# A change to a kernel

A Trainium2 kernel in raw Bass. Each change is traced through the code before it is run; then its result is given, and at the end why.

## The inputs

From the reference program:

~~~python
D_MODEL = 1024
BATCH = 1
SEQ = 512
DEPTH = 2
GRID_W = 64
CTX_LEN = 256
N_EVEN = (DEPTH + 1) // 2
N_ODD = DEPTH // 2
MLA_HEADS = 8
MLA_Q_RANK = 384
MLA_KV_RANK = 256
MLA_NOPE = 64
MLA_ROPE = 32
MLA_V = 64
MLA_QK = MLA_NOPE + MLA_ROPE
GQA_HEADS = 8
GQA_KV_HEADS = 2
GQA_DIM = 64
EVEN_SPLITS = (MLA_Q_RANK, MLA_KV_RANK, MLA_ROPE, GQA_HEADS * GQA_DIM,
               GQA_KV_HEADS * GQA_DIM, GQA_KV_HEADS * GQA_DIM)
EVEN_IN = sum(EVEN_SPLITS)
EVEN_MIX = MLA_HEADS * MLA_V + GQA_HEADS * GQA_DIM
MLSTM_HEADS = 8
MLSTM_QK = 64
MLSTM_V = 128
MLSTM_CONV = 3
MLSTM_CHUNK = 64
ODD_SPLITS = (2 * MLSTM_HEADS * MLSTM_QK, MLSTM_HEADS * MLSTM_V, MLSTM_HEADS * MLSTM_V, 4 * MLSTM_HEADS)
ODD_IN = sum(ODD_SPLITS)
D_FF = 2816
FFN_CONV = 3
Q_BLOCK = 128
ROPE_THETA = 10000.0
EPS = 1e-6
HEAD_DIM = 64
ATTN_HEADS = 8
KV_HEADS = 2
Q_PER_KV = ATTN_HEADS // KV_HEADS
ATTN_WIDTH = ATTN_HEADS * HEAD_DIM
KV_WIDTH = KV_HEADS * HEAD_DIM
WINDOW = 128
BLOCK = 128
def setup_inputs(seed=0):
    out = dict(first_inputs(seed))
    for name, value in second_inputs(seed + 1).items():
        if name != "x":
            out[name + "_2"] = value
    return out
def setup_inputs(seed=0):
    import zlib
    import numpy as np
    out = dict(_drawn_inputs(seed))
    spreads = {}
    factors = {'norm1_g': 4.199,
     'norm2_g': 2.668,
     'ffn_conv_b': 8.0,
     'mla_qa_g': 8.0,
     'mla_w_qb': 2.957,
     'mla_kva_g': 8.0,
     'mla_q_g': 8.0,
     'mla_k_g': 8.0,
     'gqa_q_g': 8.0,
     'gqa_k_g': 8.0,
     'ml_conv_b': 40.434,
     'ml_out_g': 6.998,
     'b_mod_2': 3.332,
     'g_post_2': 8.046,
     'sink_2': 24.367,
     'conv_b_2': 8.0}
    for name, (base, spread) in spreads.items():
        noise = np.random.default_rng([zlib.crc32(name.encode()), seed]).standard_normal(out[name].shape)
        drawn = base * np.exp(spread * noise) if base else spread * noise
        out[name] = __import__('jax').numpy.asarray(drawn.astype(out[name].dtype))
    for name, factor in factors.items():
        out[name] = (out[name] * factor).astype(out[name].dtype)
    return out
~~~

## The kernel

This version passes the check below. Parts that the changes do not touch are left out, as marked.

~~~python
from contextlib import ExitStack
import numpy as np
import concourse.bass as bass
from concourse import mybir
F32 = mybir.dt.float32
F32R = mybir.dt.float32r
ALU = mybir.AluOpType
AF = mybir.ActivationFunctionType
AX = mybir.AxisListType.X
P = 128
D = 1024
KD = D // P
CTX, LAT = 256, 512
TOK = CTX + LAT
HEADS = 8
FF = 2816
# ... lines 17 to 24 stand in the diff
AHEAD = 3
POOL_LO = (1, 3, 5)
# ... lines 27 to 39 left out
NO_PRODUCT = ("ada", "mod", "modsum")
class Job:
    def __init__(self, kind, src, layer, k, cols, row=0, **more):
        self.kind, self.src, self.layer, self.k, self.cols, self.row = kind, src, layer, k, cols, row
        self.m = sum(c[1] for c in cols)
        self.t0 = more.pop("t0", 0)
        self.t1 = more.pop("t1", TOK)
        self.more = more
# ... lines 48 to 53 stand in the diff
    return [(c, 8), (c + 16, 8), (None, 16), (c + 8, 8), (c + 24, 8), (None, 16)]
def turned_by_pe(j):
    return j.kind == "qk" and j.src == "w_in_2" and j.layer == 1
def stream(jobs):
    return ("jobs", jobs)
# ... lines 59 to 61 left out
def mod_jobs(src, layer, blk, groups, first=0):
    return [Job("mod", src, layer, 2, [(c * 4 * P, 4 * P)], row=q * 2 * P, blk=blk, group=c, q=q)
            for c in range(first, groups) for q in range(4)]
def with_mods(main, extra):
    out, extra, due = [], list(extra), []
    for i, j in enumerate(main):
        out.append(j)
        for d in due:
# ... lines 70 to 76 stand in the diff
            if b.more["q"] == 3:
                due.append([3, Job("modsum", b.src, b.layer, 0, [], blk=b.more["blk"], group=b.more["group"])])
    assert not extra
    return out + [d[1] for d in due]
def mixed(main, extra, per=1, every=1, ahead=False):
    out, extra = [], list(extra)
    for i, j in enumerate(main):
# ... lines 84 to 86 left out
        out.append(j)
        if not ahead and i % every == every - 1:
# ... lines 89 to 96 stand in the diff
        for i in range(a, b):
# ... lines 98 to 108 stand in the diff
    ph.append(("cvec",))
    ph.append(stream(ada_jobs("ada_w", 0, 0, 0, 16)))
    ph.append(("norm", dict(id="a1", t0=0, g="norm1", gl=0, blk=0, shift=0, scale=8)))
    even = [Job("krope", "att_w_in", 0, KD, [(None, 64)] + halves_in_quadrants(640))]
    even += [Job("keep", "att_w_in", 0, KD, [(i * P, P)], dst="CQ", at=i) for i in range(3)]
# ... lines 114 to 116 left out
    base = 672
# ... lines 118 to 123 left out
    even = [Job("qk", "mla_w_qb", 0, 3, [(h * 96, 64)] + halves_in_quadrants(h * 96 + 64), dst="MQ", at=h, g="mq_g", norm="ONES", dim=96,
                rope="M", rhs="hid") for h in range(HEADS)]
    even += [Job("kh", "mla_w_kvb", 0, 2, [(h * P, 64), (None, 64)], at=h, rhs="hid", lo=3) for h in range(HEADS)]
    even += [Job("tokmaj", "mla_w_kvb", 0, 2, [(2 * i * P + 64, 64), ((2 * i + 1) * P + 64, 64)], dst="VM",
                 at=i, width=512, rhs="hid", lo=3) for i in range(4)]
# ... lines 129 to 136 stand in the diff
    odd = [Job("gates", "ml_w_in", 0, KD, [c for d in range(2) for s in range(2)
                                           for c in [(3072 + 16 * d + 8 * r + s + 2 * i, 1) for i in range(4)] + [(None, 28)]],
               which=r) for r in range(2)]
    odd += [Job("mlqk", "ml_w_in", 0, KD, [(i * P, P)], i=i, t0=CTX if i < 4 else 0) for i in range(8)]
    odd += [Job("tokmaj", "ml_w_in", 0, KD, [(D + i * P, P)], dst="MV", at=i, width=D, rhs="h") for i in range(8)]
    odd += [Job("osig", "ml_w_in", 0, KD, [(2 * D + i * P, P)], i=i, t0=CTX) for i in range(8)]
# ... lines 143 to 149 stand in the diff
    for l in range(2):
        t0 = 0 if l == 0 else CTX
        ph.append(("norm", dict(id=f"s{l}", t0=0, g="pre_g", gl=l, blk=2 + l, shift=0, scale=8)))
        s = [Job("qk", "w_in_2", l, KD, halves_apart(j * 64) + halves_apart((j + 4) * 64), dst="SQT", at=j, scale=0.125, rope="G",
# ... lines 154 to 168 left out
        rows = [(h * 64, 64) for j in range(4) for h in (j, j + 4)] + [(768, 256), (512, 256)]
# ... lines 170 to 175 left out
def staged(js):
    out, mains, seen, group = [], [], set(), None
    def emit(stage, j):
        if (stage, j) not in seen:
# ... lines 180 to 182 left out
        if j.kind not in NO_PRODUCT and mains and summed(mains[-1]):
# ... lines 184 to 192 left out
        if j.kind in ("ada", "modsum"):
# ... lines 194 to 206 left out
    late, products = [], [j for j in js if j.kind not in ("mod", "modsum")]
    for stage, j in out:
        late.append((stage, j))
        if stage == 0:
            if j.kind in ("mod", "modsum"):
                continue
            i = products.index(j)
            late += [(3 + d, products[i - 1 - d]) for d in range(2) if i > d and products[i - 1 - d].sq]
    return late + [(3 + d, products[-1 - e]) for e, d in ((0, 0), (1, 1), (0, 1)) if products[-1 - e].sq]
def numbered():
# ... lines 217 to 231 stand in the diff
                    mods += 1
                    continue
                j.n = n
# ... lines 235 to 241 stand in the diff
    return [(0, 0, LAT)] if t0 else [(0, CTX, TOK), (1, 0, CTX)]
def segs(t0):
# ... lines 244 to 250 left out
class Engine:
# ... lines 252 to 255 left out
    def wait_ge(self, sem, value):
        if value > self.seen.get(id(sem), 0):
            self.eng.wait_ge(sem, value)
            self.seen[id(sem)] = value
    def own(self):
        return self.steps.sems[self.name], self.count
    def mark(self, *key):
        self.count += 1
        self.also(*key)
        return self.steps.sems[self.name], 1
    def also(self, *key):
        if key:
            self.steps.at[key] = (self.name, self.count)
def build_program(nc, dram, step):
    phases, jobs = numbered()
# ... lines 271 to 273 left out
    LATE_SPLITS = (13, 14, 15)
    ctx = ExitStack()
    base = 16512
# ... lines 277 to 279 left out
    X = sb("X", [P, KD, TOK], 0)
# ... lines 281 to 287 left out
    T = [sb(f"T{i}", [P, TOK], 173 + 3 * i)[:, :] for i in range(6)]
# ... lines 289 to 309 left out
    CQ = sb("CQ", [P, 3, TOK], 140)
    CKV = sb("CKV", [P, 2, TOK], 149)
# ... lines 312 to 357 left out
    pairs = [ctx.enter_context(nc.psum_tensor(f"pair{i}", [P, D], F32)) for i in range(3)]
# ... lines 359 to 361 left out
    step.sems = {n: sem(n) for n in ("pe_done", "act_done", "dve_done", "pool_done")}
# ... lines 363 to 374 left out
    ringed = [j for j in jobs if j.kind != "mod"]
# ... lines 376 to 387 left out
    def attn_pairs(which):
# ... lines 389 to 407 left out
        else:
            l = int(which[3])
            t0 = 0 if l == 0 else CTX
            for qt in range(t0 // P, 6):
# ... lines 412 to 415 left out
                ks, mask = [], None
# ... lines 417 to 443 left out
        nc.scalar.activation(dst, src, AF.Ln, bias=EPSC[0:n, :], scale=1.0 / dim).then_inc(*act.mark(*(key + ("ln",))))
        act.wait_ge(*act.own())
        nc.scalar.activation(dst, dst, AF.Exp, scale=-0.5).then_inc(*act.mark(*(key)))
# ... lines 447 to 684 left out
    def gate_rows_dve(dve, V, part):
        TT, STT, TS = V.tensor_tensor, V.scalar_tensor_tensor, V.tensor_scalar
# ... lines 687 to 729 left out
    def gate_columns_dve(dve, V, part):
        if part == 0:
            dve.wait_ge(*step("wcols"))
            rows = gate_rows(pairs[2][:, 0:TOK], 6)
# ... lines 734 to 740 left out
    def mlstm_dve(dve, V):
        TT, STT, TS = V.tensor_tensor, V.scalar_tensor_tensor, V.tensor_scalar
        dve.wait_ge(*step("rb"))
        V.tensor_copy(RB, side[1][:, 0:32]).then_inc(*dve.mark("rbread"))
        def weights(i):
# ... lines 746 to 775 left out
        def mix(h):
# ... lines 777 to 794 left out
            for j in range(4):
                hx = HX[:, h, j * P:j * P + P]
                dve.wait_ge(*step("back", h, j))
                STT(hx, out_psum(0, j)[:, 0:P], rec[:, j:j + 1], hx, ALU.mult, ALU.add).then_inc(*dve.mark("mixed", h, j))
# ... lines 799 to 806 left out
        def gate(h):
            dve.wait_ge(*step("mt", h))
            STT(OS[:, h, :], side[1][:, :], par("out_g", h), OS[:, h, :], ALU.mult, ALU.mult).then_inc(*dve.mark("hmul", h))
        def low(h):
            dve.wait_ge(*step("hhi", h))
            dve.wait_ge(*step("mt", h))
            TT(LL[:, h, :], OS[:, h, :], LH[:, h, :].bitcast(F32), ALU.subtract).then_inc(*dve.mark("hmix", h))
# ... lines 814 to 827 left out
    def _(eng):
# ... lines 829 to 831 left out
        mm = nc.tensor.matmul
        state = {"hready": [], "first": False, "columns": False, "low": False, "late": None}
# ... lines 834 to 840 stand in the diff
                key = j.more["blk"], j.more["group"]
                take("side1")
# ... lines 843 to 846 left out
                        ins = mm(side[1][32 * k:32 * k + 32, 0:2 * P], ONES[:, 0:32], ACC[:, key[1] % 2, v, half * 2 * P:half * 2 * P + 2 * P],
                                 start=True, stop=True, tile_position=(0, 32 * k))
# ... lines 849 to 855 stand in the diff
                if j.more["q"] == 0:
                    pe.wait_ge(*step("cvec", 0))
                    take("side1")
                pe.wait_ge(w_loaded[s], 16 * (j.n // NRING + 1))
# ... lines 860 to 866 left out
            if j.pair is None:
# ... lines 868 to 874 stand in the diff
            lo = j.more.get("lo", 0)
            if src == "hid":
                rh, rl = DH, DL
            elif src == "hl":
                rh, rl = LH, LL
            else:
                rh, rl = HH, HL
# ... lines 882 to 888 stand in the diff
                    mm(out[0:j.m, c:e], wh[k], b, start=False, stop=False)
                    ins = mm(out[0:j.m, c:e], wl[k], a, start=False, stop=k == j.k - 1)
            if last:
                ins.then_inc(*pe.mark("mm", j.n))
                free[pr] = [("psum_read", j.n)]
        def pe_wait_rhs(j, src, k, a, b):
            if src == "hid" and j.kind == "addx":
                pe.wait_ge(*step("hid", j.layer, j.more["step"][2], k))
# ... lines 897 to 904 left out
        def sums(sq, ones, n, rows, key, wait):
# ... lines 906 to 911 left out
        def sums_of(s, first, last, key):
            mm(sum_psum(s), ONES, first, start=True, stop=False)
            mm(sum_psum(s), ONES, last, start=False, stop=True).then_inc(*pe.mark(*key))
        def sums_of_columns(s, a, b):
            for k in range(KD):
                pe.wait_ge(*step("nsq", "s1", s, k))
# ... lines 918 to 926 left out
        def norm_sums(q):
            take(2)
            pe.wait_ge(*step("nacc", q["id"], KD - 2))
            for s, a, b in lat_first(q["t0"]):
                pe.wait_ge(*step("nsq", q["id"], s, KD - 1))
                sums_of(s, T[2][:, a:b], T[1][:, a:b], ("nss", q["id"], s))
            free[2] = [("nrstd", q["id"], s, "ln") for s, a, b in lat_first(q["t0"])]
        def part_sums(q, s):
            a, b = (CTX, TOK) if s == 0 else (0, CTX)
            take(2)
            pe.wait_ge(*step("nacc", q["id"], KD - 2, s))
            pe.wait_ge(*step("nsq", q["id"], s, KD - 1))
            sums_of(s, T[2][:, a:b], T[1][:, a:b], ("nss", q["id"], s))
            free[2] = [("nrstd", q["id"], s, "ln")]
        for p in phases:
            if p[0] == "cvec":
                pe.wait_ge(consts_loaded, 16 * 4)
            elif p[0] == "jobs":
                js = p[1]
# ... lines 946 to 950 left out
                for stage, j in staged(js):
# ... lines 952 to 956 left out
                    elif stage == 0 and normed and j is held[1]:
# ... lines 958 to 969 stand in the diff
                        if state["low"] and j.kind != "ada":
# ... lines 971 to 1030 left out
            elif p[0] == "attn":
# ... lines 1032 to 1040 left out
                def scores(p):
# ... lines 1042 to 1048 left out
                    last = [None, None]
# ... lines 1050 to 1175 left out
    def _(eng):
        act = Engine(eng, "act_done", step)
        A = nc.scalar.activation
        nsplit = [0]
        def split():
            if nsplit[0] == len(ringed):
                return
            j = ringed[nsplit[0]]
            nsplit[0] += 1
            if j.kind == "ada":
                return
            act.wait_ge(w_loaded[j.n % NRING], 16 * (j.n // NRING + 1))
            c = j.k * j.m
            act.wait_ge(*act.own())
            nc.scalar.copy(WH[:, j.n % NRING, 0:c], RAW[:, j.n % NRING, 0:c]).then_inc(*act.mark("hi", j.n))
        def epilogue(j, pr):
# ... lines 1192 to 1277 left out
            elif j.kind == "gates":
                act.wait_ge(*step("mm", j.n))
                r = m["which"]
                rows = pairs[pr][:, 0:TOK]
                if r == 0:
                    act.wait_ge(*act.own())
                    A(GR[:, 0, :], rows, AF.Identity, bias=par("gate_i")).then_inc(*act.mark("psum_read", j.n))
                else:
                    act.wait_ge(*act.own())
                    A(GR[:, 1, :], rows, AF.Identity, bias=par("gate_f")).then_inc(*act.mark("psum_read", j.n))
# ... lines 1288 to 1300 left out
            elif j.kind == "yout":
# ... lines 1302 to 1305 left out
                A(T[i % 2][:, 0:n], ps, AF.Square).then_inc(*act.mark("ysq", j.layer, i))
                if i == KD - 1:
                    act.also("psq", j.layer)
# ... lines 1309 to 1320 stand in the diff
                act.wait_ge(*step("nacc", q["id"], k - 2))
            if k < KD - 1:
                if col:
                    act.wait_ge(*step("xcol", col.n))
                A(T[k % 2 if k else 2][:, 0:n], X[:, k, q["t0"]:TOK], AF.Square).then_inc(*act.mark("nsq", q["id"], k))
                return
            for s, a, b in lat_first(q["t0"]):
                if col and not (s and col.t0):
                    act.wait_ge(*step("xcol", col.n, s))
                A(T[1][:, a:b], X[:, k, q["t0"] + a:q["t0"] + b], AF.Square).then_inc(*act.mark("nsq", q["id"], s, k))
        def features_high(q, s, a, b, ks):
            t0 = q["t0"]
            for k in ks:
                t = norm_temp(q, s, k, a, b)
                act.wait_ge(*step("nmul", q["id"], s, k))
                dst = t if k in POOL_LO else HH[:, k, t0 + a:t0 + b]
                A(dst, t, AF.Identity, bias=modv(q["blk"], q["shift"] + k, s)).then_inc(*act.mark())
                if k in POOL_LO:
                    act.wait_ge(*act.own())
                    nc.scalar.copy(HH[:, k, t0 + a:t0 + b], t).then_inc(*act.mark())
                act.also("nhi", q["id"], s, k)
        def turn_halves(j):
# ... lines 1343 to 1345 left out
            if m["dst"] in ("GK", "SK") or m["at"]:
                act.wait_ge(*step("roped", [x.n for x in ringed if x.kind == "qk" and x.n < j.n][-1]))
# ... lines 1348 to 1368 left out
        def squares_of_columns(s, a, b):
            for k in range(KD):
                act.wait_ge(*step("xfin", 0, s, k))
                A(SQC[:, k, :] if s else YB[:, k, a:b], X[:, k, a:b], AF.Square).then_inc(*act.mark("nsq", "s1", s, k))
        def mlsilu(i):
# ... lines 1374 to 1377 left out
            else:
                act.wait_ge(*act.own())
# ... lines 1380 to 1385 stand in the diff
                act.wait_ge(*step("dve_end", pi))
            if p[0] == "cvec":
# ... lines 1388 to 1391 left out
                for _ in range(AHEAD):
                    split()
            elif p[0] == "jobs":
# ... lines 1395 to 1407 stand in the diff
                        if late_context(j) == 3:
                            features_high(LAST_NORM, 1, 0, CTX, range(4, KD))
# ... lines 1410 to 1422 left out
                    if stage == 3:
                        q, k = j.sq
                        if j.kind == "addx":
                            if j.src == "ffn_w_down" and k == 0:
                                act.wait_ge(*step("hidr", j.layer, FT - 1))
# ... lines 1428 to 1550 left out
            elif p[0] == "reload":
                act.wait_ge(*step("xctx_free"))
                act.wait_ge(*step("nmul", "b1", 1, KD - 1))
                act.eng.dma_start(X[:, :, 0:CTX], dram["ctx2"]).then_inc(ctx_reloaded, 16)
    @block.vector
    def _(eng):
        dve = Engine(eng, "dve_done", step)
        V = nc.vector
# ... lines 1559 to 1564 stand in the diff
            j = ringed[nsplit[0]]
            nsplit[0] += 1
            if j.kind == "ada":
                return
            dve.wait_ge(*step("hi", j.n))
            c = j.k * j.m
            dve.wait_ge(*dve.own())
            TT(WL[:, j.n % NRING, 0:c], RAW[:, j.n % NRING, 0:c], WH[:, j.n % NRING, 0:c].bitcast(F32), ALU.subtract).then_inc(*dve.mark("lo", j.n))
# ... lines 1573 to 1578 left out
        def sink_parts():
            c = PARAMS["sink"]
            left = PAR[:, c:c + 2 * HEADS]
            for n in range(2):
                V.tensor_copy(SINKR[:, n, 0:2 * HEADS], left).then_inc(*dve.mark())
                dve.wait_ge(*dve.own())
                TT(SINKF[:, n, 0:2 * HEADS], left, SINKR[:, n, 0:2 * HEADS].bitcast(F32), ALU.subtract).then_inc(*dve.mark())
# ... lines 1586 to 1589 left out
            STT(SINKF[:, 3, 0:2 * HEADS], SINKR[:, 1, 0:2 * HEADS].bitcast(F32), IDENT[:, 1:2], SINKF[:, 2, 0:2 * HEADS], ALU.mult, ALU.add).then_inc(*dve.mark())
            dve.wait_ge(*dve.own())
            V.memset(SINKF[:, 3, 2 * HEADS:2 * HEADS + 2], 0.0).then_inc(*dve.mark())
            STT(SINKR[:, 3, 0:2 * HEADS], SINKF[:, 1, 0:2 * HEADS], IDENT[:, 2:3], SINKF[:, 3, 0:2 * HEADS], ALU.mult, ALU.add).then_inc(*dve.mark())
            dve.wait_ge(*dve.own())
            V.tensor_copy(SINKR[:, 3, 2 * HEADS:2 * HEADS + 2], SINKF[:, 3, 2 * HEADS:2 * HEADS + 2]).then_inc(*dve.mark("sinks"))
        def taps(dst, ps, t0, w0, w2, key):
            for a, b in conv_halves(t0):
                dve.wait_ge(*dve.own())
                STT(dst[:, a + 1:b], ps[:, a:b - 1], w0, dst[:, a + 1:b], ALU.mult, ALU.add).then_inc(*dve.mark())
                dve.wait_ge(*dve.own())
                STT(dst[:, a:b - 1], ps[:, a + 1:b], w2, dst[:, a:b - 1], ALU.mult, ALU.add).then_inc(*dve.mark())
            dve.also(*key)
        def epilogue(j, pr):
# ... lines 1604 to 1628 left out
            elif j.kind == "addx" and "part" in m:
                dve.wait_ge(*step("mm", j.n))
                x = X[:, m["col"], j.t0:j.t1]
                STT(x, pairs[pr][:, 0:j.t1 - j.t0], modv(m["blk"], m["gate"] + m["col"], m["part"]), x, ALU.mult, ALU.add).then_inc(*dve.mark("psum_read", j.n))
            elif j.kind == "addx":
                dve.wait_ge(*step("mm", j.n))
                for s, a, b in lat_first(j.t0):
                    x = X[:, m["col"], j.t0 + a:j.t0 + b]
                    STT(x, pairs[pr][:, a:b], modv(m["blk"], m["gate"] + m["col"], s), x, ALU.mult, ALU.add).then_inc(*dve.mark("xcol", j.n, s))
# ... lines 1638 to 1643 left out
            elif j.kind == "cc":
# ... lines 1645 to 1648 left out
                TT(CV[:, i, 0:n], CV[:, i, 0:n], ps, ALU.mult).then_inc(*dve.mark("psum_read", j.n))
                w = [par("sc_w", (l * 3 + t) * 2 + i) for t in range(3)]
                dve.wait_ge(*dve.own())
                TS(Y[:, i, 0:n], CV[:, i, 0:n], w[1], par("sc_b", l * 2 + i), ALU.mult, ALU.add).then_inc(*dve.mark())
                taps(Y[:, i, :], CV[:, i, :], j.t0, w[0], w[2], ("yconv", l, i))
            elif j.kind == "bc":
                dve.wait_ge(*step("mm", j.n))
                dve.wait_ge(*dve.own())
                TT(Y[:, m["at"], 0:n], Y[:, m["at"], 0:n], ps, ALU.mult).then_inc(*dve.mark("psum_read", j.n))
                dve.also("ymul", j.layer, m["at"])
            elif j.kind == "gc":
                dve.wait_ge(*step("psum_read", j.n))
                dve.wait_ge(*dve.own())
                TT(Y[:, m["at"], 0:n], Y[:, m["at"], 0:n], T[m["at"]][:, 0:n], ALU.mult).then_inc(*dve.mark("ydone", j.layer, m["at"]))
            elif j.kind == "yout":
# ... lines 1664 to 1667 left out
                elif i < KD - 1:
                    dve.wait_ge(*dve.own())
                    TT(T[2][:, 0:n], T[2][:, 0:n], T[i % 2][:, 0:n], ALU.add).then_inc(*dve.mark("pacc", j.layer, i))
        def accumulate(q, k, col):
            n = TOK - q["t0"]
# ... lines 1673 to 1683 stand in the diff
                dve.wait_ge(*dve.own())
                TT(T[2][:, 0:n], T[2][:, 0:n], T[k % 2][:, 0:n], ALU.add).then_inc(*dve.mark("nacc", q["id"], k))
        def add_post(l, k, s, a, b):
# ... lines 1687 to 1690 left out
            TT(x, x, YB[:, k, a:b], ALU.add).then_inc(*dve.mark("xfin", l, s, k))
        def mod_block(j):
# ... lines 1693 to 1704 left out
            for k in range(2):
                for v in range(2):
# ... lines 1707 to 1709 left out
                    else:
                        dve.wait_ge(*step("msum", j.b if k else j.b - 1, 1 - k, v))
                        STT(acc, w, c, acc, ALU.mult, ALU.add).then_inc(*dve.mark("msum", j.b, k, v))
# ... lines 1713 to 1715 left out
        def norm_scales(q):
            dve.wait_ge(*step("mod", q["blk"], q["scale"] + KD - 1))
            g = PAR[:, PARAMS[q["g"]] + q["gl"] * KD:PARAMS[q["g"]] + (q["gl"] + 1) * KD]
            for s in range(2):
# ... lines 1720 to 1725 stand in the diff
                dve.wait_ge(*step("hlo", q["id"], s, k - 4))
            dve.wait_ge(*dve.own())
            STT(t, X[:, k, t0 + a:t0 + b], AB[:, s, k:k + 1], T[3][:, a:b], ALU.mult, ALU.mult).then_inc(*dve.mark("nmul", q["id"], s, k))
        def feature_low(q, s, a, b, k):
            if k in POOL_LO:
                return
            t0, t = q["t0"], norm_temp(q, s, k, a, b)
            dve.wait_ge(*step("nhi", q["id"], s, k))
            STT(HL[:, k, t0 + a:t0 + b], t, modv(q["blk"], q["shift"] + k, s), HH[:, k, t0 + a:t0 + b].bitcast(F32), ALU.add, ALU.subtract).then_inc(*dve.mark("hlo", q["id"], s, k))
        def low_feature(name, k):
            src, g, at = (CQ, "qa_g", 0) if name == "cq" else (CKV, "kva_g", 3)
            dve.wait_ge(*step("lrstd", name))
            dve.wait_ge(*dve.own())
            STT(src[:, k, :], src[:, k, :], par(g, k), low_root[name], ALU.mult, ALU.mult).then_inc(*dve.mark())
            dve.wait_ge(*dve.own())
            V.tensor_copy(DH[:, at + k, :], src[:, k, :]).then_inc(*dve.mark())
            dve.wait_ge(*dve.own())
            TT(DL[:, at + k, :], src[:, k, :], DH[:, at + k, :].bitcast(F32), ALU.subtract).then_inc(*dve.mark("low", at + k))
        def scale_stage(j):
            m = j.more
            if j.kind == "modsum":
# ... lines 1747 to 1750 left out
                for t in range(2):
                    got = pairs[2][:, t * P:t * P + P].rearrange("p (s h x) -> p h s x", s=2, h=2)[:, :, :, 0]
                    to = MOD[:, c:c + 8].rearrange("p (h t s) -> p h t s", h=2, t=2)[:, :, t, :]
                    TT(to, got, PAR[:, b + t:b + t + 3:2].unsqueeze(2).to_broadcast([P, 2, 2]), ALU.add).then_inc(*dve.mark())
# ... lines 1755 to 1757 left out
            if j.kind == "ada":
# ... lines 1759 to 1764 left out
                V.tensor_reduce(to, strips, AX, ALU.add).then_inc(*dve.mark())
# ... lines 1766 to 1784 left out
            elif j.kind == "kh":
# ... lines 1786 to 1790 left out
                TT(MK[64:128, m["at"], :], KR[64:128, :], R[64:128, :], ALU.mult).then_inc(*dve.mark("kready", j.n))
        def rope_stage(j):
# ... lines 1793 to 1797 left out
            if j.kind == "krope" or j.more["rope"] == "M":
                t = (RT_GQ if j.kind == "krope" else RT_MQ)[:, :]
                dve.wait_ge(*dve.own())
                TT(t[64:96, :], x[96:128, :], sin[96:128, :], ALU.mult).then_inc(*dve.mark())
                TT(t[96:128, :], x[64:96, :], sin[64:96, :], ALU.mult).then_inc(*dve.mark())
                dve.wait_ge(*dve.own())
                TT(x[64:128, :], x[64:128, :], cos[64:128, :], ALU.mult).then_inc(*dve.mark())
                dve.wait_ge(*dve.own())
                TT(x[64:128, :], x[64:128, :], t[64:128, :], ALU.add).then_inc(*dve.mark("roped", j.n))
# ... lines 1807 to 1810 left out
            TT(x, x, cos, ALU.mult).then_inc(*dve.mark())
            TT(t, side[0][:, :] if turned_by_pe(j) else t, sin, ALU.mult).then_inc(*dve.mark("rotread", j.n))
            dve.wait_ge(*dve.own())
            TT(x, x, t, ALU.add).then_inc(*dve.mark("roped", j.n))
        dve.wait_ge(consts_loaded, 16 * 4)
        for pi, p in enumerate(phases):
# ... lines 1817 to 1819 left out
            if p[0] == "cvec":
# ... lines 1821 to 1827 left out
                    TS(par(name), par(name), float(dim ** -0.5), None, ALU.mult).then_inc(*dve.mark())
                sink_parts()
# ... lines 1830 to 1840 stand in the diff
                        if summed(j) or j.kind == "tokmaj":
                            side_jobs = [x for x in js[:i] if x.alt == j.alt and (summed(x) or x.kind == "tokmaj")]
                            last = side_jobs[-1] if side_jobs else None
                            step.at[("sqfree", j.n)] = step.at.get(("ss" if summed(last) else "vturn", last.n), ("dve_done", 0)) if last else ("dve_done", 0)
                            step.at[("ssfree", j.n)] = step.at[("sqfree", j.n)]
# ... lines 1846 to 1865 stand in the diff
                            V.tensor_copy(BAND[:, 1:3, :], CONST[:, 5:7, :]).then_inc(*dve.mark())
                            V.tensor_copy(BAND[:, 3, :], ONES).then_inc(*dve.mark("band", f"win{j.layer}"))
# ... lines 1868 to 1870 left out
                        if late_context(j) == 2:
                            dve.wait_ge(*step("nrstd", "s1", 1))
# ... lines 1873 to 1897 left out
                    if stage == 0 and j.kind == "mod":
                        mod_block(j)
                    if stage == 1:
                        scale_stage(j)
# ... lines 1902 to 1908 stand in the diff
                if nxt and nxt[0] == "attn":
                    dve.also("attn_free", nxt[1])
                    dve.also("ready", nxt[1])
            elif p[0] == "norm":
# ... lines 1913 to 1918 left out
                for s, a, b in lat_first(t0)[1 if q["id"] in SPLIT_NORMS else 0:1 if q["id"] == "s1" else 2]:
                    dve.wait_ge(*step("nrstd", q["id"], s))
# ... lines 1921 to 2035 left out
    def _(eng):
        pool = Engine(eng, "pool_done", step)
        for p in phases:
# ... lines 2039 to 2045 left out
            elif p[0] == "attn":
                w = p[1]
                prs = attn_pairs(w)
                if w == "even":
                    last = max(i for i, x in enumerate(prs) if not x["split"])
# ... lines 2051 to 2071 left out
            elif p[0] == "jobs":
                for j in p[1]:
                    if j.kind == "val":
                        i, n, at = j.more["i"], TOK - j.t0, j.more["at"]
                        pool.wait_ge(*step("val", j.layer, i))
# ... lines 2077 to 2082 left out
    def _(eng):
        sp = Engine(eng, "sp", step)
        eng.dma_start(PAR[:], dram["params"]).then_inc(consts_loaded, 16)
        eng.dma_start(CONST[:], dram["consts"]).then_inc(consts_loaded, 16)
        for j in jobs:
            c = j.k * j.m
            src = dram["w"][offs[j]:offs[j] + P * c].rearrange("(p c) -> p c", p=P)
            if j.kind == "mod":
                if j.b == 0:
                    sp.wait_ge(*step("pv", "even", len(attn_pairs("even")) // 2 - 1))
                if j.more["blk"] == 2 and j.more["group"] == 0 and j.more["q"] == 0:
                    sp.wait_ge(*step("hmix", HEADS - 1))
                    sp.wait_ge(*step("mt", HEADS - 1))
                    sp.wait_ge(*step("hhi", HEADS - 1))
                if j.b >= 4:
                    sp.wait_ge(*step("modread", j.b - 4))
# ... lines 2099 to 2105 stand in the diff
                eng.dma_start(X[:], dram["x"]).then_inc(consts_loaded, 16)
        for k in range(KD):
            sp.wait_ge(*step("xfin", 1, 0, k))
            eng.dma_start(dram["out"][k * P:(k + 1) * P, :], X[:, k, CTX:TOK]).then_inc(stored, 16)
        eng.wait_ge(stored, 16 * KD)
    ctx.close()
    step.known = True
def rope_rows(dim, n_freq):
    inv = np.float32(10000.0) ** (-np.arange(n_freq, dtype=np.float32) / np.float32(n_freq))
    t = np.arange(LAT)
    row, col = (t // 64).astype(np.float32), (t % 64).astype(np.float32)
# ... lines 2117 to 2134 left out
    for o, rows, sign in ((64, np.r_[0:8, 16:24], 1.0), (96, np.r_[8:16, 24:32], -1.0)):
# ... lines 2136 to 2150 left out
def lay_out(x):
# ... lines 2152 to 2161 left out
    for name, src in (("norm1", "norm1_g"), ("norm2", "norm2_g"), ("ada_b", "ada_b"), ("mod_b", "b_mod_2"),
                      ("ffn_w", "ffn_conv_w"), ("ffn_b", "ffn_conv_b"), ("qa_g", "mla_qa_g"), ("kva_g", "mla_kva_g"),
                      ("ml_w", "ml_conv_w"), ("ml_b", "ml_conv_b"), ("out_g", "ml_out_g"), ("pre_g", "g_pre_2"),
                      ("post_g", "g_post_2"), ("sc_w", "conv_w_2"), ("sc_b", "conv_b_2")):
        put(name, columns(x[src]))
    for name, src in (("mq_g", "mla_q_g"), ("mk_g", "mla_k_g")):
# ... lines 2168 to 2174 left out
    gate = np.asarray(x["ml_gate_b"]).reshape(4, HEADS)
# ... lines 2176 to 2182 left out
    jobs = numbered()[1]
    parts = []
# ... lines 2185 to 2202 left out
    def tokens(a):
        return np.asarray(a)[0].T.reshape(KD, P, -1).transpose(1, 0, 2)
    both = np.concatenate([tokens(x["ctx"]), tokens(x["x"])], 2)
    return dict(w=w, params=par, consts=consts, rope=rope, x=np.ascontiguousarray(both),
                ctx2=np.ascontiguousarray(tokens(x["ctx_2"])), dft_lat=dft["dft_lat"], dft_ctx=dft["dft_ctx"], dft_w=dw)
def tensors(nc, arrays):
    dram = {n: nc.dram_tensor(f"in_{n}", a.shape, F32, kind="ExternalInput").ap() for n, a in arrays.items()}
    dram["out"] = nc.dram_tensor("out_x", (D, LAT), F32, kind="ExternalOutput").ap()
# ... lines 2211 to 2215 left out
    step = Steps()
# ... lines 2217 to 2221 left out
~~~

## The check

Each version is built for the chip and then run in the instruction-level simulator with its race detector on. The run must end, and the outputs must be finite and agree with the reference within bounds. A version can fail by a data race, a semaphore race, a deadlock, NaN or inf, wrong values, a read of memory that it has not written, or a refusal by the build. The simulator fills memory that was never written with NaN and refuses most reads of bytes that still belong to an earlier tile.

## Change 1, to the kernel above

~~~diff
--- before.py
+++ after.py
@@ -17,8 +17,8 @@
 FT = FF // P
 GROUPS = [(0, 4), (4, 10), (10, 16), (16, 22)]
 SPLIT_NORMS = ("a2", "b1")
-SUMS_AFTER = 0
-FEATURES_AT = {2: (0, 1), 3: (2,), 4: (3, 4), 5: (5,), 6: (6, 7)}
+WHOLE = 4
+FEATURES_AT = {5: (0, 1), 6: (2, 3), 7: (4, 5, 6, 7)}
 EPS = 1e-6
 MASKED = -1e30
 NRING = 4
@@ -48,6 +48,9 @@
         self.n = None
         self.sq = None
         self.pair = None
+        self.weights = more.pop("weights", self)
+        self.last_use = self
+        self.weights.last_use = self
 def halves_apart(c):
     return [(c, 16), (c + 32, 16), (c + 16, 16), (c + 48, 16)]
 def halves_in_quadrants(c):
@@ -70,7 +73,7 @@
             d[0] -= 1
         if due and due[0][0] == 0:
             out.append(due.pop(0)[1])
-        room = j.kind == "val" or (j.kind == "gate" and (j.more["i"] % 2 or j.more["g"] == 0)) or (j.kind == "addx" and "part" not in j.more and (j.more["col"] % 2 or (j.layer == 0 and j.more["step"][2] < 3)))
+        room = j.kind == "val" or (j.kind == "gate" and (j.more["i"] % 2 or j.more["g"] == 0)) or (j.kind == "addx" and not j.more["ends"] and (j.more["col"] % 2 or (j.layer == 0 and j.more["step"][2] < 3)))
         if room and extra:
             b = extra.pop(0)
             out.append(b)
@@ -89,8 +92,10 @@
             out += extra[:per]
             extra = extra[per:]
     return out + extra
-def token_parts():
-    return [dict(part=0, t0=CTX), dict(part=1, t0=0, t1=CTX)]
+def in_parts(product):
+    latent = [product(m, part=0, t0=CTX) for m in range(WHOLE, KD)]
+    return [product(m) for m in range(WHOLE)] + latent + [
+        product(j.more["col"], part=1, t1=CTX, weights=j) for j in latent]
 def ffn_jobs(layer, t0):
     out = []
     for g, (a, b) in enumerate(GROUPS):
@@ -98,11 +103,9 @@
             out.append(Job("gate", "ffn_w_up", layer, KD, [(i * P, P)], t0=t0, i=i, g=g, at=i - a))
             out.append(Job("val", "ffn_w_up", layer, KD, [(FF + i * P, P)], t0=t0, i=i, g=g, at=i - a))
         def down(m, **tokens):
-            out.append(Job("addx", "ffn_w_down", layer, b - a, [(m * P, P)], row=a * P, base=t0, col=m,
-                           blk=layer, gate=40, rhs="hid", step=("down", layer, g, m), **tokens))
-        for part in token_parts() if b == FT and t0 == 0 else [dict(t0=t0)]:
-            for m in range(KD):
-                down(m, **part)
+            return Job("addx", "ffn_w_down", layer, b - a, [(m * P, P)], row=a * P, base=t0, col=m,
+                       blk=layer, gate=40, rhs="hid", ends=b == FT and t0 == 0, step=("down", layer, g, m), **tokens)
+        out += in_parts(down) if b == FT and t0 == 0 else [down(m, t0=t0) for m in range(KD)]
     return out
 def plan():
     ph = []
@@ -129,8 +132,8 @@
     ph.append(stream(mixed(even, ada_jobs("ada_w", 0, 0, 28, 40), 1, ahead=True)))
     ph.append(("attn", "even"))
     rows = [(0, 512)] + [(512 + h * 64, 64) for j in range(4) for h in (j, j + 4)]
-    ph.append(stream([Job("addx", "att_w_out", 0, KD, [(m * P, P)], rows=rows, col=m, blk=0, gate=16, rhs="h",
-                          step=("attout", m), **part) for part in token_parts() for m in range(KD)]))
+    ph.append(stream(in_parts(lambda m, **more: Job("addx", "att_w_out", 0, KD, [(m * P, P)], rows=rows, col=m, blk=0, gate=16,
+                                                    rhs="h", ends=True, step=("attout", m), **more))))
     ph.append(("norm", dict(id="a2", t0=0, g="norm2", gl=0, blk=0, shift=24, scale=32)))
     ph.append(stream(with_mods(ffn_jobs(0, 0), mod_jobs("ada_w", 0, 0, 12, 10) + mod_jobs("ada_w", 1, 1, 12))))
     ph.append(("norm", dict(id="b1", t0=0, g="norm1", gl=1, blk=1, shift=0, scale=8)))
@@ -143,7 +146,7 @@
     ph.append(stream(odd))
     ph.append(("mlstm",))
     ph.append(stream([Job("addx", "ml_w_out", 0, KD, [(m * P, P)], col=m, blk=1, gate=16, rhs="hl", t0=CTX,
-                          step=("mlout", m)) for m in range(KD)]))
+                          ends=True, step=("mlout", m)) for m in range(KD)]))
     ph.append(("norm", dict(id="b2", t0=CTX, g="norm2", gl=1, blk=1, shift=24, scale=32)))
     ph.append(("reload",))
     ph.append(stream(with_mods(ffn_jobs(1, CTX), mod_jobs("w_mod_2", 0, 2, 6) + mod_jobs("w_mod_2", 1, 3, 6))))
@@ -217,15 +220,21 @@
     ph = plan()
     for a, p in zip(ph, ph[1:]):
         if p[0] == "norm" and a[0] == "jobs":
-            parts = 2 if p[1]["id"] in SPLIT_NORMS else 1
-            last = a[1][3:3 + KD] if p[1]["id"] == "a1" else [j for j in a[1] if j.kind not in NO_PRODUCT][-KD * parts:]
+            last = a[1][3:3 + KD] if p[1]["id"] == "a1" else [j for j in a[1] if j.kind not in NO_PRODUCT][-KD:]
+            if p[1]["id"] in SPLIT_NORMS:
+                last = [j for j in a[1] if j.kind == "addx" and j.more["ends"]]
             for k, j in enumerate(last):
-                j.sq = (p[1], k % KD)
+                j.sq = (p[1], j.more["col"] if p[1]["id"] in SPLIT_NORMS else k)
     n = alt = mods = 0
+    shared = 10000
     for p in ph:
         if p[0] == "jobs":
             for j in p[1]:
                 if j.kind == "modsum":
+                    continue
+                if j.weights is not j:
+                    j.n = shared
+                    shared += 1
                     continue
                 if j.kind == "mod":
                     j.b = mods
@@ -235,7 +244,11 @@
                 n += 1
                 j.alt = alt % 2
                 alt += j.kind != "ada"
-    return ph, [j for p in ph if p[0] == "jobs" for j in p[1] if j.kind != "modsum"]
+    return ph, [j for p in ph if p[0] == "jobs" for j in p[1] if j.kind != "modsum" and j.weights is j]
+def second_use(j):
+    return j.weights is not j
+def held_back(j):
+    return j.last_use is not j and j.more["col"] > WHOLE
 def conv_halves(t0):
     return [(0, LAT)] if t0 else [(0, CTX), (CTX, TOK)]
 def lat_first(t0):
@@ -834,7 +847,7 @@
         def take(bank):
             for key in free.pop(bank, []):
                 pe.wait_ge(*step(*key))
-        def job(j, tokens=None, last=True):
+        def job(j, tokens=None, last=True, ks=None):
             if j.kind == "mod":
                 return
             if j.kind == "modsum":
@@ -849,7 +862,7 @@
                 ins.then_inc(*pe.mark("strips", *key))
                 free["side1"] = [("arow",) + key]
                 return
-            s = j.n % NRING
+            s = j.weights.n % NRING
             wh, wl = ([t[:, s, k * j.m:(k + 1) * j.m] for k in range(j.k)] for t in (WH, WL))
             if j.kind == "ada":
                 half, round = j.more["q"] // 2, j.more["q"] % 2
@@ -868,7 +881,7 @@
                 j.pair = uses[0] % 2
                 uses[0] += 1
                 take(j.pair)
-                pe.wait_ge(*step("lo", j.n))
+                pe.wait_ge(*step("lo", j.weights.n))
             pr = j.pair
             out = pairs[pr]
             src = j.more.get("rhs", "h")
@@ -882,7 +895,7 @@
             off = 0 if src == "hl" else j.t0 - j.more.get("base", 0)
             n = j.t1 - j.t0
             for c, e in tokens or [(c, min(n, c + 512)) for c in range(0, n, 512)]:
-                for k in range(j.k):
+                for k in ks or range(j.k):
                     pe_wait_rhs(j, src, k + lo, j.t0 + c, j.t0 + e)
                     a, b = rh[:, lo + k, off + c:off + e], rl[:, lo + k, off + c:off + e]
                     mm(out[0:j.m, c:e], wh[k], a, start=k == 0, stop=False)
@@ -958,12 +971,19 @@
                         job(j, [(512, TOK), (CTX, 512)], last=False)
                         for x in held:
                             job(x, [(0, CTX)])
+                    elif stage == 0 and j.kind == "addx" and j.src == "ffn_w_down" and j.more["col"] < 2:
+                        job(j, ks=range(j.k - 1), last=False)
+                        if j.more["col"] == 0:
+                            first_down = j
+                        else:
+                            for x in (first_down, j):
+                                job(x, ks=[j.k - 1])
                     elif stage == 0:
                         if state["columns"] and j not in held:
                             sums_of_columns(1, 0, CTX)
                             state["columns"] = False
                         job(j)
-                        if j.sq and j.more.get("part") == 1 and j.sq[1] == SUMS_AFTER:
+                        if second_use(j) and j.sq[1] == WHOLE:
                             part_sums(j.sq[0], 0)
                         if j.n == FIRST_SUMS:
                             norm_sums(FIRST_NORM)
@@ -1309,12 +1329,14 @@
                 A(YB[:, i, 0:n], ps, AF.Copy, scale=1.0).then_inc(*act.mark("psum_read", j.n))
         def square(q, k, col=None):
             if q["id"] in SPLIT_NORMS:
-                s = col.more["part"]
-                if k >= 3:
-                    act.wait_ge(*step("nacc", q["id"], k - 2, s))
+                for s in (0, 1) if k < WHOLE else (col.more["part"],):
+                    if k >= 3:
+                        act.wait_ge(*step("nacc", q["id"], k - 2, s))
                 act.wait_ge(*step("xcol", col.n))
                 dst = T[1] if k == KD - 1 else T[k % 2 if k else 2]
-                A(dst[:, col.t0:col.t1], X[:, k, col.t0:col.t1], AF.Square).then_inc(*act.mark("nsq", q["id"], s, k))
+                A(dst[:, col.t0:col.t1], X[:, k, col.t0:col.t1], AF.Square).then_inc(*act.mark())
+                for s in (0, 1) if k < WHOLE else (col.more["part"],):
+                    act.also("nsq", q["id"], s, k)
                 return
             n = TOK - q["t0"]
             if k >= 3:
@@ -1380,6 +1402,7 @@
                 A(LK[:, i - 4, :], T[i % 2], AF.Silu).then_inc(*act.mark("mlsilu", i))
         act.wait_ge(consts_loaded, 16 * 4)
         uses = [0]
+        late_split = False
         for pi, p in enumerate(phases):
             act.also("act_end", pi)
             if p[0] in ("norm", "lownorm", "attn", "mlstm", "post") and (p[0] != "norm" or p[1]["id"] not in ("s1",) + SPLIT_NORMS):
@@ -1395,13 +1418,20 @@
                 js = p[1]
                 for stage, j in staged(js):
                     if stage == 0 and j.kind != "mod":
-                        if j.kind != "modsum" and j.n not in LATE_SPLITS:
+                        if j.kind != "modsum" and j.n not in LATE_SPLITS and not second_use(j) and not held_back(j):
                             split()
-                        if j.sq and j.more.get("part") == 1:
+                        if j.kind not in NO_PRODUCT and late_split:
+                            split()
+                            late_split = False
+                        if second_use(j):
                             q, k = j.sq
-                            if k == SUMS_AFTER + 1:
+                            if k == WHOLE + 1:
                                 norm_root(q, 0, CTX, TOK)
-                            features_high(q, 0, CTX, TOK, FEATURES_AT.get(k, ()))
+                            features_high(q, 0, CTX, TOK, FEATURES_AT.get(k, ())[0:2])
+                            if k in (WHOLE + 1, KD - 1):
+                                split()
+                                late_split = k == KD - 1
+                            features_high(q, 0, CTX, TOK, FEATURES_AT.get(k, ())[2:])
                         if late_context(j) == 2:
                             norm_root(LAST_NORM, 1, 0, CTX)
                             features_high(LAST_NORM, 1, 0, CTX, range(0, 4))
@@ -1559,6 +1589,7 @@
         TT, STT, TS = V.tensor_tensor, V.scalar_tensor_tensor, V.tensor_scalar
         nsplit = [0]
         uses = [0]
+        late_split = False
         def split():
             if nsplit[0] == len(ringed):
                 return
@@ -1673,11 +1704,14 @@
             if k == KD - 1:
                 return
             if q["id"] in SPLIT_NORMS:
-                s, c = col.more["part"], slice(col.t0, col.t1)
-                dve.wait_ge(*step("nsq", q["id"], s, k))
+                parts, c = (0, 1) if k < WHOLE else (col.more["part"],), slice(col.t0, col.t1)
+                for s in parts:
+                    dve.wait_ge(*step("nsq", q["id"], s, k))
                 if k:
                     dve.wait_ge(*dve.own())
-                    TT(T[2][:, c], T[2][:, c], T[k % 2][:, c], ALU.add).then_inc(*dve.mark("nacc", q["id"], k, s))
+                    TT(T[2][:, c], T[2][:, c], T[k % 2][:, c], ALU.add).then_inc(*dve.mark())
+                    for s in parts:
+                        dve.also("nacc", q["id"], k, s)
                 return
             dve.wait_ge(*step("nsq", q["id"], k))
             if k:
@@ -1720,6 +1754,10 @@
                 c = modcol(q["blk"]) + 2 * q["scale"] + s
                 dve.wait_ge(*dve.own())
                 STT(AB[:, s, :], MOD[:, c:c + 2 * KD - 1:2], 1.0, g, ALU.add, ALU.mult).then_inc(*dve.mark())
+        def norm_feature(q, k):
+            feature(q, 0, CTX, TOK, k)
+            if k >= 2:
+                feature_low(q, 0, CTX, TOK, k - 2)
         def feature(q, s, a, b, k):
             t0, t = q["t0"], norm_temp(q, s, k, a, b)
             if k - 4 in POOL_LO:
@@ -1830,11 +1868,16 @@
                 dve.also("xready", "a1")
             elif p[0] == "jobs":
                 js = p[1]
+                products = [j for j in js if j.kind not in NO_PRODUCT]
+                summed_early = []
                 for stage, j in staged(js):
                     if stage == 0 and j.kind not in ("mod", "modsum"):
                         i = js.index(j)
-                        if j.n not in LATE_SPLITS[:-1]:
+                        if j.n not in LATE_SPLITS[:-1] and not second_use(j) and not held_back(j):
                             split()
+                        if j.kind not in NO_PRODUCT and late_split:
+                            split()
+                            late_split = False
                         if j.n == LATE_SPLITS[-1] + 1:
                             split()
                         j.pair_dve = uses[0] % 2
@@ -1846,20 +1889,28 @@
                             side_jobs = [x for x in side_jobs if summed(x)]
                             last = side_jobs[-1] if side_jobs else None
                             step.at[("rfree", j.n)] = step.at.get(("kready" if last.kind == "kh" else "scaled", last.n), ("dve_done", 0)) if last else ("dve_done", 0)
-                        if j.sq and j.more.get("part") == 1:
-                            if j.sq[1] == 0:
-                                norm_scales(j.sq[0])
-                            for k in FEATURES_AT.get(j.sq[1], ()):
-                                if k == 0:
-                                    dve.wait_ge(*step("nrstd", j.sq[0]["id"], 0))
-                                feature(j.sq[0], 0, CTX, TOK, k)
-                                if k >= 2:
-                                    feature_low(j.sq[0], 0, CTX, TOK, k - 2)
-                            if j.sq[1] == KD - 1:
-                                feature_low(j.sq[0], 0, CTX, TOK, KD - 2)
-                                feature_low(j.sq[0], 0, CTX, TOK, KD - 1)
+                        if second_use(j):
+                            q, k = j.sq
+                            if k == WHOLE + 1:
+                                dve.wait_ge(*step("nrstd", q["id"], 0))
+                            for f in FEATURES_AT.get(k, ())[0:2]:
+                                norm_feature(q, f)
                         epilogue(j, uses[0] % 2)
                         uses[0] += j.kind != "ada"
+                        if j.sq and j.more.get("part") == 0 and j.sq[1] == KD - 1:
+                            norm_scales(j.sq[0])
+                            before = products[products.index(j) - 1]
+                            accumulate(*before.sq, before)
+                            summed_early.append(before)
+                        if second_use(j):
+                            if k in (WHOLE + 1, KD - 1):
+                                split()
+                                late_split = k == KD - 1
+                            for f in FEATURES_AT.get(k, ())[2:]:
+                                norm_feature(q, f)
+                            if k == KD - 1:
+                                feature_low(q, 0, CTX, TOK, KD - 2)
+                                feature_low(q, 0, CTX, TOK, KD - 1)
                         if j.kind == "silu" and (j.more["dst"], j.more["at"]) == ("GA", 3):
                             dve.wait_ge(*step("hlo", f"s{j.layer}", 1, POOL_LO[-1]))
                             V.tensor_copy(BAND[:, 0, :], IDENT).then_inc(*dve.mark())
@@ -1902,7 +1953,8 @@
                     if stage == 2:
                         rope_stage(j)
                     if stage == 4:
-                        accumulate(*j.sq, j)
+                        if j not in summed_early:
+                            accumulate(*j.sq, j)
                 nxt = phases[pi + 1] if pi + 1 < len(phases) else None
                 if nxt and nxt[0] == "norm":
                     dve.also("xready", nxt[1]["id"])
@@ -2099,7 +2151,7 @@
                 eng.dma_start(MODW[:, j.b % 4].rearrange("p k c -> p (k c)"), src).then_inc(mod_loaded[j.b % 4], 16)
                 continue
             if j.n >= NRING:
-                sp.wait_ge(*step("mm", j.n - NRING))
+                sp.wait_ge(*step("mm", ringed[j.n - NRING].last_use.n))
             eng.dma_start(RAW[:, j.n % NRING, 0:c], src).then_inc(w_loaded[j.n % NRING], 16)
             if j.n == 1:
                 eng.dma_start(TR[:], dram["rope"]).then_inc(consts_loaded, 16)
~~~

### Trace

1. Hunks in order.
 - Constants: `SUMS_AFTER` goes, `WHOLE = 4` comes, `FEATURES_AT` has keys 5, 6, 7.
 - `Job`: `weights`, `last_use`.
 - `with_mods`: `room` tests `ends`.
 - `in_parts`: columns 0-3 whole, 4-7 latent, then 4-7 context on the same weights. Used for `att_w_out` and the last layer-0 `ffn_w_down` group.
 - `numbered`: `sq` by column; second uses numbered from 10000 and left out of `jobs`.
 - PE `job`: slot and `lo` from `j.weights`; `ks`; down columns 0 and 1 interleaved; `part_sums` after second use 4.
 - ACT: `square` per part; withheld and late splits; features.
 - DVE: `accumulate` per part, early accumulate, `norm_feature`, the same splits.
 - SP: the wait for a ring slot uses `last_use`.

2. Construction. `more.pop("weights", self)` acts on the dict already stored in `self.more`, so neither object keeps the key. A second use sets `j.last_use` on its latent job. Whole jobs get `t0=0`, `t1=TOK`; second uses get `t0=0`, `t1=CTX`. In `with_mods`, every `addx` is a down job carrying `ends`. The rooms stay the same: 22 `val`, 13 `gate` (all four of g 0, nine odd ones after) and 24 down columns make 59. Extras are 2*4 + 12*4 = 56, so `assert not extra` holds.

3. Numbering. Let N be column 0. Latent 4-7 are N+4..N+7, and the next stream starts at N+8. The returned list drops second uses, so `ringed[n]` still has number n. Does the missing `alt` on a second use raise an error? `x.alt` is read only in a stream before a summed or `tokmaj` job; these streams hold neither. Before, a site advanced `alt` by 16; now by 8, while `uses` advances by 12. All are even, so parities agree.

4. Weight ring, NRING 4. N+4..N+7 fill all four slots. ACT and DVE split three ahead: column 4 latent splits N+7, since `held_back` needs `col > WHOLE`. Columns 5, 6, 7 and the second uses skip the ordinary split. The three skipped splits return at second use 5 (N+8), second use 7 (N+9) and the next product (N+10, beside its ordinary N+11).
 Could N+8 overwrite a slot in use? SP waits `step("mm", ringed[j.n - NRING].last_use.n)`, which for N+8 is second use 4. N+9 waits on second use 5, N+10 on 6, N+11 on 7. ACT's copy waits on `w_loaded`, and DVE's subtract on `hi`. At second use 5, N+8 needs only the matmul of second use 4, already issued ahead on PE. The next stream's first two products need N+8 and N+9, whose splits precede them. The slots are safe and no cycle appears.

5. Square buffers. Column 0 goes to T[2], 1 to T[1], 2 to T[0], 3 to T[1], 4 and 6 to T[0], 5 and 7 to T[1]. Latent squares use 256..768, context ones 0..256. Column 3 waits for `nacc` 1 of both parts; column 4 part s for `nacc` 2 of s, which `dve.also("nacc", q["id"], k, s)` records for both. `act.mark()` with no key increments, then `also` records the same count. Every reuse has its wait.

6. The early accumulate. After latent column 7's epilogue, DVE accumulates column 6 latent. `staged` emits stage 4 of column 5 only after stage 0 of column 7. So `nacc` 6 now comes before `nacc` 5 on DVE. Does `part_sums` read T[2] too early? It waits for `nacc` KD-2, which no longer covers column 5, and also for `nsq` 7. That square on ACT waits for `nacc` k - 2 = 5 first, so `nsq` 7 is incremented after column 5's add finished. The chain DVE add, ACT square, PE sum orders the read. The two DVE adds into T[2] each have `dve.wait_ge(*dve.own())`, as the Trainium skill's VectorE page requires for a same-engine read after write.
 Can the early wait hang? `nsq` 6 part 0 comes from ACT's stage 3 of column 6, needing `xcol` of column 6 and `nacc` 4. Stage 4 of column 4 is emitted at column 6, earlier. ACT does not wait for column 7 there. When stage 4 of column 6 arrives, `summed_early` skips it: no double add.

7. The `xcol` wait. The printed `"part"` branch of the epilogue shows only `psum_read`; where `xcol` is recorded for part jobs is left out. Whole jobs reach `mark("xcol", j.n, s)`, and the unkeyed form used by `square` stands in left-out lines. No printed line shows either missing.

8. Second uses, by engine. PE: second 4, `part_sums`, second 5, 6, 7. `part_sums` needs `nsq` 7, which ACT does after its stage 0 of second 4. At second 5 ACT runs `norm_root`, then high features 0 and 1; DVE waits `nrstd`, makes features 0 and 1, then runs the epilogue. ACT's high features need only those `nmul`s. Both split N+8.
 Second 6: DVE features 2 and 3; low 0 waits for high 0 from second 5. Second 7: DVE features 4 and 5; low 2 waits high 2 from ACT's second 6. Feature 5 waits for `hlo` 1, the pool's share. After the epilogue DVE waits for `hi` of N+9; ACT reaches it after high 4 and 5, whose `nmul`s precede. Then features 6 and 7, lows 4, 6 and 7. DVE waits for high 4 after feature 6 is issued and ACT waits for `nmul` 6: no loop. Pairs: second 7 takes second 5's pair, released by an epilogue after features 0 and 1, which do not depend on second 7.
 Do the features overwrite operands? For `att_w_out`, PE reads HH columns 0..256 while ACT writes 256..768. Latent reads ended before `part_sums` on PE.

9. `norm_scales` for `b1` needs modulation through column 15 of blk 1, group 3, which is extras 8+12..8+15, rooms long before the ends. The variables `q` and `k` set before the epilogue are not rebound in that iteration.

10. Down columns 0 and 1. `ks=range(j.k - 1)`, then `ks=[j.k - 1]`. With j.k 4, the first pass does k 0-2 with `start` at 0 in each token range, in separate banks; the last pass adds k 3 with `stop`. The columns use different pairs, so one start clears no bits of the other: the Trainium skill's PSUM page limits a clear to its bank.
 Could delaying column 0's `mm` hang DVE? Column 1's first pass needs `lo` of its weights (split three products earlier), its pair (last `val`, read at that stage 0) and earlier hidden rows. All precede DVE's column 0 epilogue. A `modsum` between the two columns waits for `msum` of a mod block issued three main jobs earlier. The final `k` waits for the last hidden row, as column 0 needs anyway. `j.pair` is set, so the second call takes no bank, and `mm` is marked once there.

11. PSUM reads. A second use writes 256 columns of its pair, a latent one 512, one bank each; the epilogue reads `0:j.t1 - j.t0`. Whole jobs write 768 columns as two ranges. No new operand form or buffer arises.

12. Context sums. Part 1's accumulates keep their order, so `nacc` 6 part 1 follows 5. `late_split` lives across phases in each engine's body, so the next stream picks up N+10 on both ACT and DVE, in the same ring order.

13. Weighing. No printed line yields a failure. The riskiest access is PE's read of T[2] after the reordered accumulate; `act.wait_ge(*step("nacc", q["id"], k - 2, s))` in `square` closes it, by way of `nsq` 7. The remaining risk sits in left-out lines, such as the recording of `xcol`. The forecast is a pass.

Verdict before the run: it passes the check (chance of passing: 83 in 100).

### Result

The version passed the check. It also gave the right result on a Trainium2 chip.

## Why change 1 passed

A near version deadlocked:

~~~text
DeadlockException: Deadlock detected!
simulate(): machine quiescent with 45 timeline(s) still parked — deadlock:
  core 0 I-14766: parked on SemWait { wait: SyncWait { sync_type: semaphore, id: 102, ant_name: Some("dve_done"), wait_mode: sem_ge_imm, wait_value: Some(595), wait_reg: None }, receive_overhead_ns: 8 }
  core 0 I-18446: parked on SemWait { wait: SyncWait { sync_type: semaphore, id: 101, ant_name: Some("act_done"), wait_mode: sem_ge_imm, wait_value: Some(480), wait_reg: None }, receive_overhead_ns: 11 }
[cut]
~~~

From that version to this one:

~~~diff
--- before.py
+++ after.py
@@ -1428,8 +1428,9 @@
                             if k == WHOLE + 1:
                                 norm_root(q, 0, CTX, TOK)
-                            features_high(q, 0, CTX, TOK, FEATURES_AT.get(k, ()))
+                            features_high(q, 0, CTX, TOK, FEATURES_AT.get(k, ())[0:2])
                             if k in (WHOLE + 1, KD - 1):
                                 split()
                                 late_split = k == KD - 1
+                            features_high(q, 0, CTX, TOK, FEATURES_AT.get(k, ())[2:])
                         if late_context(j) == 2:
                             norm_root(LAST_NORM, 1, 0, CTX)
~~~

The tightest place is second use 7, where `FEATURES_AT` gives features 4 to 7. DVE issues `feature` for 4 and 5, runs the epilogue, then calls `split()`, which waits `dve.wait_ge(*step("hi", j.n))`. Features 6 and 7 follow that. ACT produces `hi` in its own `split()`. It therefore must not ask for `nmul` 6 before that split. The slices `FEATURES_AT.get(k, ())[0:2]` before ACT's `split()` and `[2:]` after it give ACT the same order as DVE, so each wait names work that the other engine has already been able to issue.

The near version differs only there: ACT called `features_high` on all four before the split. ACT would wait for `nmul` 6 on `dve_done`, while DVE waited for `hi` on `act_done` before issuing feature 6. That cycle exists on every schedule. The message's two parked waits, `dve_done` at 595 and `act_done` at 480, are likely this pair; it does not name the engines, and the rest of its 45 timelines are cut. The rule comes from the code: both engines run their own streams in program order, so no wait's producer may stand behind a wait that depends on it.

The trace in hindsight. The forecast was right. Step 8 decided it: "ACT reaches it after high 4 and 5, whose `nmul`s precede" is exactly what the near version lacked. Step 13 ranked the T[2] read as riskiest, though the near version failed at the split instead. Step 10's "With j.k 4" holds only for the first FFN group: `GROUPS` gives the other three `j.k` 6, so there the first pass does `k` 0-4 and the last adds `k` 5, and its conclusion stands. Recounted: 59 rooms for 56 extras, `alt` by 8 and `uses` by 12 per site, ring numbers N+8 to N+11, and lows 4, 6 and 7 with 5 left to the pool. Step 7 rested on left-out lines for `xcol`; the pass settles that it is recorded for part jobs.

To carry over. When two in-order engines each interleave a producer step with waits on the other, as here with weight splits and norm features, list both programs at every loop value, the last included. Check that each wait's producer comes ahead of any wait that depends on it.
